# A change to a kernel

A Trainium2 kernel in Tile. Each change is traced through the code before it is run; then its result is given, and at the end why.

## The inputs

From the reference program:

~~~python
D_MODEL = 1024
BATCH = 1
SEQ = 128
DEPTH = 1
DEC_BATCH = 1
DEC_SEQ = 512
PAST_LEN = 128
F32 = jnp.float32
GRID_W = 64
DA_HEADS = 4
DA_HEAD_DIM = 64
DA_WIDTH = DA_HEADS * 2 * DA_HEAD_DIM
ROPE_PAIRS_PER_AXIS = DA_HEAD_DIM // 4
ROPE_BASE = 10000.0
Q_BLOCK = 128
RW_HEADS = 8
RW_HEAD_DIM = 64
RW_WIDTH = RW_HEADS * RW_HEAD_DIM
DECAY_LORA = 64
AAA_LORA = 64
GATE_LORA = 128
RW_COLS = 3 * RW_WIDTH + DECAY_LORA + AAA_LORA + GATE_LORA
RW_LNX_EPS = 64e-5
N_IN = 3 * DA_WIDTH + RW_COLS + 2 * D_MODEL
D_FF = 2816
CONV_W = 3
LN_EPS = 1e-5
ALPHA = (2.0 * DEPTH) ** 0.25
BETA = (8.0 * DEPTH) ** -0.25
kernel_name = 'hybrid_diffattn_birwkv7_prefix_dit_step'
_drawn_inputs = setup_inputs
def setup_inputs(seed: int = 0) -> dict:
    key = jax.random.key(seed)
    ks = iter(jax.random.split(key, 48))
    def nrm(shape, scale):
        return scale * jax.random.normal(next(ks), shape, F32)
    L = DEPTH
    D = D_MODEL
    return {
        'x_prompt': nrm((BATCH, SEQ, D), 1.0),
        'x_sample': nrm((DEC_BATCH, DEC_SEQ, D), 1.0),
        'cache_k': nrm((DEC_BATCH, L, PAST_LEN, DA_HEADS, 2, DA_HEAD_DIM), 1.0),
        'cache_v': nrm((DEC_BATCH, L, PAST_LEN, DA_HEADS, 2 * DA_HEAD_DIM), 1.0),
        'state_rwkv': nrm((DEC_BATCH, L, 2, RW_HEADS, RW_HEAD_DIM, RW_HEAD_DIM), 0.1),
        'c': nrm((DEC_BATCH, D), 1.0),
        'c_ctx': nrm((D,), 1.0),
        'w_ada': nrm((L, D, 6 * D), D ** -0.5),
        'b_ada': nrm((L, 6 * D), 0.02),
        'w_in': nrm((L, D, N_IN), D ** -0.5),
        'rw_mu': jax.random.uniform(next(ks), (L, 2, RW_COLS), F32, 0.0, 0.5),
        'rw_w0': nrm((L, 2, RW_WIDTH), 0.5),
        'rw_w_up': nrm((L, 2, DECAY_LORA, RW_WIDTH), 0.5 * DECAY_LORA ** -0.5),
        'rw_a0': nrm((L, 2, RW_WIDTH), 0.3),
        'rw_a_up': nrm((L, 2, AAA_LORA, RW_WIDTH), AAA_LORA ** -0.5),
        'rw_g_up': nrm((L, GATE_LORA, RW_WIDTH), GATE_LORA ** -0.5),
        'rw_k_k': 0.85 + nrm((L, RW_WIDTH), 0.05),
        'rw_k_a': 1.0 + nrm((L, RW_WIDTH), 0.05),
        'rw_r_k': nrm((L, RW_HEADS, RW_HEAD_DIM), 0.1),
        'rw_lnx_g': 1.0 + nrm((L, RW_WIDTH), 0.05),
        'rw_lnx_b': nrm((L, RW_WIDTH), 0.02),
        'da_lambda': nrm((L, 4, DA_HEAD_DIM), 0.1),
        'da_subln_g': 1.0 + nrm((L, 2 * DA_HEAD_DIM), 0.05),
        'w_o_attn': nrm((L, DA_WIDTH, D), DA_WIDTH ** -0.5),
        'w_o_rwkv': nrm((L, RW_WIDTH, D), RW_WIDTH ** -0.5),
        'w_out': nrm((L, D, D), BETA * D ** -0.5),
        'ln1_g': 1.0 + nrm((L, D), 0.05),
        'ln1_b': nrm((L, D), 0.02),
        'w_up': nrm((L, D, 2 * D_FF), D ** -0.5),
        'conv_w': nrm((L, CONV_W, D_FF), CONV_W ** -0.5),
        'conv_b': nrm((L, D_FF), 0.02),
        'w_down': nrm((L, D_FF, D), BETA * D_FF ** -0.5),
        'ln2_g': 1.0 + nrm((L, D), 0.05),
        'ln2_b': nrm((L, D), 0.02),
    }
def setup_inputs(seed=0):
    import zlib
    import numpy as np
    out = dict(_drawn_inputs(seed))
    spreads = {}
    factors = {'state_rwkv': 8.0,
     'rw_lnx_g': 8.0,
     'rw_lnx_b': 48.707,
     'da_lambda': 2.856,
     'da_subln_g': 8.0,
     'ln1_b': 2.996,
     'conv_b': 8.0,
     'ln2_b': 2.844}
    for name, (base, spread) in spreads.items():
        noise = np.random.default_rng([zlib.crc32(name.encode()), seed]).standard_normal(out[name].shape)
        drawn = base * np.exp(spread * noise) if base else spread * noise
        out[name] = __import__('jax').numpy.asarray(drawn.astype(out[name].dtype))
    for name, factor in factors.items():
        out[name] = (out[name] * factor).astype(out[name].dtype)
    return out
~~~

## The kernel

This version passes the check below. Parts that the changes do not touch are left out, as marked.

~~~python
import math
from contextlib import ExitStack
import numpy as np
import concourse.bass as bass
import concourse.tile as tile
from concourse import mybir
from concourse.masks import make_identity
from concourse._compat import with_exitstack
F32 = mybir.dt.float32
F32R = mybir.dt.float32r
AF = mybir.ActivationFunctionType
ALU = mybir.AluOpType
AX = mybir.AxisListType
PSUM = bass.MemoryType.PSUM
P = 128
TP, TS, T = 128, 512, 640
D = 1024
KB = D // P
DFF = 2816
# ... lines 20 to 25 left out
NCH = 10
CH = 64
# ... lines 28 to 41 left out
UPB = 1
# ... lines 43 to 60 left out
def tile_layer(ctx, tc, x_prompt, x_sample, cache_k, cache_v, state_rwkv, c, c_ctx, w_ada, b_ada, w_in,
# ... lines 62 to 66 left out
    def chain(prev, bi):
        if prev is not None:
            tc.add_manual_dep(bi.ins, prev.ins.name,
# ... lines 70 to 72 left out
    const = ctx.enter_context(tc.tile_pool(name="const", bufs=1))
    wpool = ctx.enter_context(tc.tile_pool(name="wpool", bufs=2))
    psD = ctx.enter_context(tc.tile_pool(name="psD", bufs=2, space=PSUM))
    ident = const.tile([P, P], F32, name="ident")
# ... lines 77 to 100 left out
        ps = pool.tile([P, 512], F32, name="ps_v", **kw)
# ... lines 102 to 109 left out
    def ada_steps(c0, n, load, ps, small):
        prev = [None]
        wd = n // 4
        bank = [ps]
        def step(kb):
            wa = load(w_ada[kb * P:(kb + 1) * P, c0:c0 + n])
            if bank[0] is None:
                bank[0] = psD.tile([P, 512], F32, name="ps_d")
            elif callable(bank[0]):
                bank[0] = bank[0]()
            ps = bank[0]
            for j in range(4):
                prev[0] = chain(prev[0], nc.tensor.matmul(ps[32 * j:32 * j + 32, 0:wd], s32[:, kb, :], wa[:, j * wd:(j + 1) * wd],
                                start=kb == 0, stop=kb == KB - 1))
# ... lines 124 to 149 left out
    def load_w(src, kb, ncol=P, lo_eng=None, pin=lambda i: i):
# ... lines 151 to 162 left out
    def pq(bi):
        if order[0]:
            order[1] = chain(order[1], bi)
        return bi
    def dense(*args):
        for _ in dense_steps(*args):
            pass
    def dense_steps(slabs, kb, xh, xl, evac, extra=0, new=None):
        pss = [None, None]
        for s0, n, wh, wl in slabs:
            for hf in range(2):
                sl = slice(hf * (HALF + extra), extra + (hf + 1) * HALF)
# ... lines 175 to 177 left out
                for k in range(n):
                    g = s0 + k
                    for z, (w, x) in enumerate(((wh, xh), (wh, xl), (wl, xh))):
                        pq(nc.tensor.matmul(pd, w[:, k, :], x[:, g, sl], start=g == 0 and z == 0, stop=g == kb - 1 and z == 2))
                        if k < n - 1 or z < 2 or s0 + n < kb:
                            yield 1
                if s0 + n == kb:
                    evac(hf, pd)
                    yield 1
    def split(hi, lo, src, lo_eng=None):
        nc.scalar.copy(out=hi, in_=src)
        (lo_eng or nc.vector).tensor_tensor(out=lo, in0=src, in1=hi.bitcast(F32), op=ALU.subtract)
# ... lines 190 to 199 left out
    hpool = h_ctx.enter_context(tc.tile_pool(name="hpool", bufs=1, side="right"))
    hh = hpool.tile([P, KB, 2 + T], F32R, name="hh")
    hl = hpool.tile([P, KB, 2 + T], F32R, name="hl")
    def project_in(w, evac, scale=1.0, new=None):
        def ev(hf, pd):
            if hf == 0:
                ev.bs = const.tile([P, 2], F32, name="bs", tag="bs", bufs=2)
                nc.vector.tensor_scalar(out=ev.bs, in0=pd[:, 0:2], scalar1=scale, scalar2=None, op0=ALU.mult)
                evac(slice(0, TP), pd[:, 2:2 + TP], ev.bs[:, 0:1])
                evac(slice(TP, HALF), pd[:, 2 + TP:2 + HALF], ev.bs[:, 1:2])
            else:
                evac(slice(HALF, T), pd, ev.bs[:, 1:2])
        yield from dense_steps(w, KB, hh, hl, ev, 2, new)
    W_RW = 1536
    psR = mixin.enter_context(tc.tile_pool(name="psR", bufs=1, space=PSUM))
    def bank(pool, tag, bufs=1):
        return pool.tile([P, 512], F32, name="ps_" + tag, tag=tag, bufs=bufs)
    cb = mixin.enter_context(tc.tile_pool(name="cb", bufs=1))
    mk = cb.tile([P, 2, P], F32, name="mk")
    nc.sync.dma_start(out=mk, in_=masks.rearrange("d p n -> p d n"))
    bl = cb.tile([P, 2, P], F32, name="bl")
    nc.sync.dma_start(out=bl, in_=blocks.rearrange("d p n -> p d n"))
    bones, cmat = bl[:, 0, :], bl[:, 1, :]
    scm = cb.tile([P, NCH, 65], mybir.dt.bfloat16, name="scm")
    nc.gpsimd.memset(scm, 1.0)
    nc.gpsimd.memset(scm[:, :, 0:1], 0.0)
    raw = [cb.tile([P, 644], F32, name=f"raw{i}") for i in range(2)]
    for rt in raw:
# ... lines 228 to 233 stand in the diff
        shb = sp.tile([P, 512], F32, name="shb")
        sh = sp.tile([P, KB, 32], F32, name="sh")
        shh, shl = (sp.tile([P, KB, 32], F32R, name=n_) for n_ in ("shh", "shl"))
        v0 = load_vecs(vecs0, 256, sp, nc.scalar)
        wfh, wfl = (sp.tile([P, KB, 4, P], F32R, name=n_) for n_ in ("wfh", "wfl"))
        wab = [sp.tile([P, KB, 256], F32, name=f"wa{q}") for q in range(6)]
        def load_first(b, blk):
            for s0 in (0, SLAB):
                ws = wst[2 * (b % 2) + s0 // SLAB]
                nc.sync.dma_start(out=ws, in_=w_in[s0 * P:(s0 + SLAB) * P, W_RW + blk * P:W_RW + (blk + 1) * P].rearrange("(k p) n -> p k n", p=P))
# ... lines 244 to 248 left out
        def ada1(ps, was, turned, dst, bias):
            n = len(was)
            prev = None
            for q, wa in enumerate(was):
                for k in range(4):
                    for j in range(4):
                        kb = 4 * (j // 2) + k
                        prev = chain(prev, pq(nc.tensor.matmul(ps[32 * j:32 * j + 32, q * P:(q + 1) * P], s32[:, kb, :],
                                     wa[:, kb, (j % 2) * P:(j % 2 + 1) * P], start=k == 0, stop=k == 3)))
            adas = sp.tile([P, n * P], F32, name="adas", tag=f"adas{n}", bufs=2 if n == 1 else 1)
            nc.scalar.copy(out=adas, in_=ps[:, 0:n * P])
            for q in range(n):
                pq(nc.tensor.transpose(out=turned[:, q * P:(q + 1) * P], in_=adas[:, q * P:(q + 1) * P], identity=ident))
            mt = turned.rearrange("p (q y j r) -> p y q j r", y=2, j=2, r=32)
            d4, b4 = dst.rearrange("p (q j) v -> p q j v", j=2), bias.rearrange("p (q j) -> p q j", j=2)
            for q in range(n):
                nc.vector.tensor_tensor(out=d4[:, q], in0=mt[:, 0, q, :, 0:2], in1=b4[:, q].unsqueeze(2).broadcast_to([P, 2, 2]), op=ALU.add)
                nc.vector.tensor_tensor(out=d4[:, q], in0=mt[:, 1, q, :, 0:2], in1=d4[:, q], op=ALU.add)
        def first_dense(b, pss, kbs):
            for hf in range(2):
                sl = slice(2 + hf * HALF, 2 + (hf + 1) * HALF)
                for kb in kbs:
                    for z, (w, x) in enumerate(((wfh, hh), (wfh, hl), (wfl, hh))):
                        pq(nc.tensor.matmul(pss[hf][:, 0:HALF], w[:, kb, b, :], x[:, kb, sl], start=kb == 0 and z == 0, stop=kb == KB - 1 and z == 2))
# ... lines 273 to 276 left out
        cv = vec("cc", 0, 16)
        nc.scalar.activation(out=sil, in_=cv, func=AF.Tanh, scale=0.5)
# ... lines 279 to 282 left out
        pss = [[psD.tile([P, 512], F32, name="ps_d") for _ in range(2)], [bank(psR, "m", 2) for _ in range(2)]]
        for q in range(4):
# ... lines 285 to 290 left out
            for k2 in range(2):
                kb = 2 * q + k2
                px, pe = bank(psR, "ch", 2), ps[:, (2 + k2) * P:(3 + k2) * P]
                for b in range(5):
                    pq(nc.tensor.transpose(out=px[:, b * P:(b + 1) * P] if b < 4 else pe, in_=xt[:, b, k2 * P:(k2 + 1) * P], identity=ident))
                for o, n, src, v in ((0, P, px[:, 0:P], 0), (P, 3 * P, px[:, P:4 * P], 1), (4 * P, P, pe, 1)):
                    hi, lo = (x[:, kb, 2 + o:2 + o + n] for x in (hh, hl))
# ... lines 298 to 309 left out
        ps, ps2 = (psS.tile([P, 512], F32, name="ps_ada", tag="ada") for _ in range(2))
# ... lines 311 to 315 left out
        ps = psS.tile([P, 512], F32, name="ps_ada", tag="ada")
# ... lines 317 to 321 left out
        nc.scalar.copy(out=shb[0:32, :], in_=ps[0:32, :])
        ps = psS.tile([P, 512], F32, name="ps_ada", tag="ada")
# ... lines 324 to 344 left out
    def token_shift(blk, out, pool, first=None, new=None):
# ... lines 346 to 352 left out
        elif first > 1:
            ps = firsts[first - 2]
            for v, cols, src in ((0, slice(0, TP), ps[0][:, 0:TP]), (1, slice(TP, HALF), ps[0][:, TP:HALF]), (1, slice(HALF, T), ps[1][:, 0:HALF])):
                evac(cols, src, bias0[:, first, v:v + 1])
        tmp = pool.tile([P, 650], F32, name="shtmp", tag="f", bufs=FB)[:, 0:642]
        nc.scalar.activation(out=tmp, in_=rt[:, 1:643], func=AF.Copy, scale=cmu[:, blk:blk + 1])
# ... lines 359 to 370 left out
    def pull(n):
        for _ in range(n):
            if next(flow[0], None) is None:
                while later:
                    later.pop(0)[1]()
                return False
            for x in later:
                x[0] -= 1
            while later and later[0][0] <= 0:
                later.pop(0)[1]()
        return True
    def side(n=1):
        while sides and n:
            n -= 1
            if next(sides[0], None) is None:
                del sides[0]
    def need(i, key):
        while key not in R[i] and pull(1):
            pass
    order[0] = True
    rwctx = ExitStack()
    FB = 8
    rp = rwctx.enter_context(tc.tile_pool(name="rp", bufs=1, reuse_waits="tile"))
    def ft(name, w=T):
        return rp.tile([P, 650], F32, name=name, tag="f", bufs=FB)[:, 0:w]
    lwf = ft("lwf")
    for _ in token_shift(12, lwf, rp, 0):
        pass
    nc.scalar.activation(out=lwf[0:64, :], in_=lwf[0:64, :], func=AF.Tanh)
    for x, o in ((xw, 0), (xa, 64)):
        here, there = slice(o, o + 64), slice(64 - o, 128 - o)
        nc.scalar.copy(out=x[here, :], in_=lwf[here, :])
        nc.vector.tensor_copy(out=x[there, :], in_=x[here, :])
        nc.vector.tensor_tensor(out=lw[here, :], in0=lwf[here, :], in1=x[here, :].bitcast(F32), op=ALU.subtract)
    for _ in token_shift(13, sg, rp, 1):
        pass
    nc.scalar.activation(out=sg, in_=sg, func=AF.Tanh, scale=0.5)
    nc.vector.tensor_scalar(out=sg, in0=sg, scalar1=0.5, scalar2=0.5, op0=ALU.mult, op1=ALU.add)
    R = [dict() for _ in range(4)]
    def rw_a(i):
        cs = slice(i * P, (i + 1) * P)
        upw = cb.tile([P, 2, P], F32, name="upw", tag="upw", bufs=1)
        nc.sync.dma_start(out=upw[0:64], in_=rw_w_up[:, :, cs].rearrange("d k n -> k d n"))
        nc.sync.dma_start(out=upw[64:128], in_=rw_a_up[:, :, cs].rearrange("d k n -> k d n"))
        ups_ = rp.tile([P, 2, 2, P], F32R, name="ups", tag="ups", bufs=UPB)
        for z, o in ((0, 0), (1, 64)):
# ... lines 417 to 430 stand in the diff
        yield from token_shift(8 + i, v, rp, None, newx())
        R[i].update(v_in=1)
    def rsqrt_heads(x, op, floor):
        ps = bank(psR, "m", 2)
        for b in range(5):
            pq(nc.tensor.matmul(ps[:, 2 * b:2 * b + 2], x[:, b * P:(b + 1) * P], bones[:, 0:P:64], start=True, stop=True))
        rn = rp.tile([P, 5, 2], F32, name="rn", tag="rn", bufs=2)
        nc.vector.tensor_scalar(out=rn, in0=ps[:, 0:10].rearrange("p (b e) -> p b e", e=2), scalar1=floor, scalar2=None, op0=op)
        for b0, b1 in RNB:
            nc.gpsimd.tensor_tensor(out=rn[:, b0:b1], in0=rn[:, b0:b1], in1=mhalf.unsqueeze(2).broadcast_to([P, b1 - b0, 2]), op=ALU.pow)
        return rn
    def spread(rn):
        rx = ft("rx").rearrange("p (b m) -> p b m", m=P)
        for b0, b1 in RNB:
            (nc.scalar.copy if RXA == 1 else nc.gpsimd.tensor_copy if RXA == 2 else nc.vector.tensor_copy)(
                out=rx[:, b0:b1].rearrange("p b (e m) -> p b e m", e=2), in_=rn[:, b0:b1].unsqueeze(3).broadcast_to([P, b1 - b0, 2, CH]))
        for hf in range(2):
            ps = bank(psR, "m", 2)
            for t0, n, b, o in ((0, 128, 0, 0), (128, 128, 1, 0), (256, 64, 2, 0), (0, 64, 2, 64), (64, 128, 3, 0), (192, 128, 4, 0))[3 * hf:3 * hf + 3]:
                pq(nc.tensor.matmul(ps[:, t0:t0 + n], rx[:, b, :], ident[:, o:o + n], start=True, stop=True))
            yield ps
    PE_ = [nc.vector if ch == "v" else nc.gpsimd for ch in PRE]
    def rw_b(i):
        r, kr, v, upw = (R[i][k] for k in ("r", "kr", "v", "upw"))
# ... lines 455 to 460 stand in the diff
        for hf, ps in enumerate(spread(rn)):
            sl = slice(hf * HALF, (hf + 1) * HALF)
            nc.vector.scalar_tensor_tensor(out=kk[:, sl], in0=kr[:, sl], scalar=vec("kk", i), in1=ps[:, 0:HALF], op0=ALU.mult, op1=ALU.mult)
            yield 1
        AR = [rp.tile([P, NCH, 2, CH], F32, name=f"AR{d}", tag=f"ar{d}", bufs=2) for d in range(2)]
        BK = [rp.tile([P, NCH, 2, CH], F32, name=f"BK{d}", tag="bk", bufs=2) for d in range(2)]
        gs = rp.tile([P, 2, 12], F32, name="gs", tag="gs", bufs=2)
        nc.gpsimd.memset(gs, 0.0)
        kfs = []
        r3, kk3 = (t.rearrange("p (c s) -> p c s", s=CH) for t in (r, kk))
        for d in range(2):
            ld = rp.tile([P, NCH, 65], F32, name="ld", tag="f", bufs=FB)
            ta = ft("ta")
            for hf in range(2):
                sl = slice(hf * HALF, (hf + 1) * HALF)
                ps = bank(psR, "m", 2)
                pq(nc.tensor.matmul(ps[:, 0:HALF], upw[:, 0, d, :], xw[:, sl], start=True, stop=False))
                pq(nc.tensor.matmul(ps[:, 0:HALF], upw[0:64, 0, d, :], lw[0:64, sl], start=False, stop=True))
                nc.scalar.activation(out=ld[:, 5 * hf:5 * hf + 5, 1:65], in_=ps[:, 0:HALF].rearrange("p (c s) -> p c s", s=CH), func=AF.Tanh, scale=0.5, bias=hw0[:, 4 * d + i:4 * d + i + 1])
                ps = bank(psR, "m", 2)
                pq(nc.tensor.matmul(ps[:, 0:HALF], upw[:, 1, d, :], xa[:, sl], start=True, stop=False))
                pq(nc.tensor.matmul(ps[:, 0:HALF], upw[64:128, 1, d, :], lw[64:128, sl], start=False, stop=True))
                nc.scalar.activation(out=ta[:, sl], in_=ps[:, 0:HALF], func=AF.Tanh, scale=0.5, bias=ha0[:, 4 * d + i:4 * d + i + 1])
                yield 1
# ... lines 485 to 487 left out
            yield 1
# ... lines 489 to 491 left out
            yield 1
            mid, tot = E[:, :, 32], E[:, :, 64]
            tm = rp.tile([P, NCH], F32, name="tm", tag="tm", bufs=2)
            nc.vector.tensor_tensor(out=tm, in0=tot, in1=mid, op=ALU.subtract)
            if d == 0:
                nc.vector.tensor_tensor(out=gs[:, 0, 0:9], in0=tm[:, 0:9], in1=E[:, 1:10, 32], op=ALU.add)
                nc.vector.tensor_copy(out=gs[:, 0, 1:2], in_=tm[:, 1:2])
                nc.vector.tensor_copy(out=gs[:, 0, 10:11], in_=E[:, 2, 32:33])
            else:
                nc.vector.tensor_tensor(out=gs[:, 1, 1:10], in0=E[:, 1:10, 32], in1=tm[:, 0:9], op=ALU.add)
                nc.vector.tensor_copy(out=gs[:, 1, 0:1], in_=E[:, 0, 32:33])
                nc.vector.tensor_copy(out=gs[:, 1, 10:11], in_=tm[:, 9:10])
            md = rp.tile([P, NCH], F32, name="md", tag="md", bufs=2)
            nc.vector.tensor_copy(out=md, in_=mid)
            Ec = E
            PE_[0].tensor_tensor(out=Ec, in0=E, in1=md.unsqueeze(2).broadcast_to([P, NCH, 65]), op=ALU.subtract)
            yield 1
            big = rp.tile([P, NCH, 65], F32, name="big", tag="f", bufs=FB)
            sgn = 1.0 if d == 0 else -1.0
            inc = slice(1, 65) if d == 0 else slice(0, 64)
            exc = slice(0, 64) if d == 0 else slice(1, 65)
            nc.scalar.activation(out=big, in_=Ec, func=AF.Exp, scale=sgn)
            inv = Ec[:, :, inc]
            nc.scalar.activation(out=inv, in_=inv, func=AF.Exp, scale=-sgn)
            yield 1
            rev = slice(None, None, 1 if d == 0 else -1)
            PE_[1].tensor_tensor(out=AR[d][:, :, 0, rev], in0=kk3, in1=big[:, :, exc], op=ALU.mult)
            PE_[2].tensor_tensor(out=AR[d][:, :, 1, :], in0=r3, in1=big[:, :, inc], op=ALU.mult)
            yield 1
            nb = BK[d][:, :, 0, rev]
            nc.vector.scalar_tensor_tensor(out=nb, in0=ta.rearrange("p (c s) -> p c s", s=CH), scalar=1.0, in1=kk3, op0=ALU.add, op1=ALU.mult)
            yield 1
            nc.vector.scalar_tensor_tensor(out=nb, in0=nb, scalar=-0.5, in1=inv, op0=ALU.mult, op1=ALU.mult)
            yield 1
            nc.vector.tensor_scalar(out=ta, in0=ta, scalar1=hka[:, i:i + 1], scalar2=hka1[:, i:i + 1], op0=ALU.mult, op1=ALU.add)
            kf = ta
            PE_[3].tensor_tensor(out=kf, in0=kr, in1=ta, op=ALU.mult)
            yield 1
            kfs.append(kf)
            nc.vector.tensor_tensor(out=BK[d][:, :, 1, rev], in0=kf.rearrange("p (c s) -> p c s", s=CH), in1=inv, op=ALU.mult)
            yield 1
        nc.scalar.activation(out=gs, in_=gs, func=AF.Exp)
        bon = kfs[0]
        PE_[4].tensor_tensor(out=bon, in0=kfs[0], in1=kfs[1], op=ALU.add)
        nc.vector.scalar_tensor_tensor(out=bon, in0=bon, scalar=vec("rk", i), in1=r, op0=ALU.mult, op1=ALU.mult)
        vrev = ft("vrev")
        nc.scalar.copy(out=vrev.rearrange("p (c s) -> p c s", s=CH), in_=v.rearrange("p (c s) -> p c s", s=CH)[:, :, ::-1])
# ... lines 539 to 545 stand in the diff
            prev = None
            for q in range(4):
                d, cc = (4 * j + q) // NCH, (4 * j + q) % NCH
# ... lines 549 to 555 stand in the diff
                if d0 == d1:
                    nc.vector.tensor_tensor(out=MS[:, q0:q0 + 4, :], in0=ps.rearrange("p (c s) -> p c s", s=P),
                                            in1=mk[:, d0:d0 + 1, :].broadcast_to([P, 4, P]), op=ALU.mult)
                else:
# ... lines 560 to 566 stand in the diff
        R[i].update(UV=UV)
        for d, src in ((0, v), (1, vrev)):
            for p0, n in ((0, 4), (4, 1)):
                ps = bank(psR, "m", 2)
                for q in range(n):
                    pq(nc.tensor.transpose(out=ps[:, q * P:(q + 1) * P], in_=src[:, (p0 + q) * P:(p0 + q + 1) * P], identity=ident))
                for par in range(2):
                    nc.scalar.copy(
                        out=UV[64:128, :, d, 2 * p0 + par:2 * (p0 + n):2, :].rearrange("p e c s -> p c e s"),
                        in_=ps[64 * par:64 * par + 64, 0:n * P].rearrange("p (c e s) -> p c e s", e=2, s=CH))
                yield 1
        BT = rp.tile([P, 2 * NCH, P], F32, name="BT", tag="bt")
        R[i].update(BT=BT)
        for g in range(5):
            ps = bank(psR, "m", 2)
            for q in range(4):
                dc = g * 4 + q
                pq(nc.tensor.transpose(out=ps[:, q * P:(q + 1) * P], in_=BK[dc // NCH][:, dc % NCH, :, :], identity=ident))
            nc.scalar.copy(out=BT[:, g * 4:g * 4 + 4, :], in_=ps.rearrange("p (c s) -> p c s", s=P))
            yield 1
        UVf = UV.rearrange("p e d c s -> p e (d c) s")
        for g in range(3):
            n = 8 if g < 2 else 4
            ps = bank(psR, "m", 2)
            for q in range(n):
                for e in range(2):
                    pq(nc.tensor.matmul(ps[64 * e:64 * e + 64, q * 64:q * 64 + 64], MS[64:128, e * 20 + g * 8 + q, 0:64],
                                        UVf[64:128, e, g * 8 + q, :], start=True, stop=True))
            for e in range(2):
                nc.scalar.copy(out=UVf[0:64, e, g * 8:g * 8 + n, :], in_=ps[64 * e:64 * e + 64, 0:n * 64].rearrange("p (k s) -> p k s", s=CH))
            yield 1
        R[i].update(d_in=1)
    def rw_i(i):
        MS = R[i]["MS"]
        X = rp.tile([104, 32, 32], F32, name="X", tag="st")
        tmp = rp.tile([104, 256], F32, name="tmpx", tag="tmpx")
        nc.gpsimd.memset(X[32:64], 0.0)
        prev = None
        for y in range(2):
            ps = bank(psR, "m", 2).rearrange("p (t s) -> p t s", s=32)
            for t in range(16):
# ... lines 608 to 616 stand in the diff
            n = 31 - j
            tv = tmp[:, 0:j * n].rearrange("p (t r) -> p t r", r=j)
            nc.vector.tensor_tensor(out=tv, in0=X[:, j:j + 1, 0:j].broadcast_to([104, n, j]),
# ... lines 620 to 626 stand in the diff
        for y in (1, 0):
            ps = bank(psR, "m", 2)
            for u in (3, 2, 1, 0):
                c0 = 128 * (4 * y + u)
                prev = chain(prev, pq(nc.tensor.transpose(out=ps[:, 104 * u:104 * u + 104], in_=Xf[:, c0:c0 + 128], identity=ident[0:104, 0:104])))
            for q in range(4):
                for b in range(2):
                    t0 = 32 * b + 16 * y + q
# ... lines 635 to 646 stand in the diff
            g, sl = ix % 4, ix // 4
            pq(nc.tensor.matmul(ps[32 * g:32 * g + 32, sl * 32:sl * 32 + 32], MS[0:32, ix, 32:64], Y11[:, ix, :], start=True, stop=True))
# ... lines 649 to 655 stand in the diff
            pq(nc.tensor.matmul(ps[32 * g:32 * g + 32, sl * 32:sl * 32 + 32], Vt[32:64, ix, :], MS[32:64, ix, 32:64], start=True, stop=True))
        for g in range(4):
# ... lines 658 to 718 stand in the diff
            pq(nc.tensor.transpose(out=ps[0:64, d * P:(d + 1) * P], in_=FS[:, d, :], identity=ident))
        nc.scalar.copy(out=fo, in_=ps[0:64, 0:256].rearrange("p (d k) -> p d k", d=2))
        for d in range(2):
            nc.sync.dma_start(out=new_s[d, 2 * i:2 * i + 2].rearrange("e v k -> v e k"), in_=fo[:, d, :].rearrange("p (e k) -> p e k", e=2))
# ... lines 723 to 728 stand in the diff
            vals = [(d, cc, 0) for cc in range(c0, c0 + n) for d in range(2)]
            states = [(d, cc, 1) for cc in range(c0, c0 + n) for d in range(2) if (d, cc) not in ((0, 0), (1, 1))]
            todo = vals + states
            prev = None
            for z, (d, cc, kind) in enumerate(todo):
                for e in range(2):
                    hs = slice(64 * e, 64 * e + 64)
# ... lines 736 to 742 stand in the diff
        for hf in range(2):
            sl = slice(hf * HALF, (hf + 1) * HALF)
            ps = bank(psR, "m", 2)
# ... lines 746 to 751 stand in the diff
            yield 1
        for hf, ps in enumerate(spread(rn)):
            sl = slice(hf * HALF, (hf + 1) * HALF)
            nc.vector.tensor_tensor(out=yc[:, sl], in0=yc[:, sl], in1=ps[:, 0:HALF], op=ALU.mult)
            yield 1
        for hf in range(2):
            sl = slice(hf * HALF, (hf + 1) * HALF)
            ps = bank(psR, "m", 2)
            pq(nc.tensor.matmul(ps[:, 0:HALF], bones, bon[:, sl], start=True, stop=True))
            nc.vector.tensor_tensor(out=v[:, sl], in0=ps[:, 0:HALF], in1=v[:, sl], op=ALU.mult)
            yield 1
        nc.vector.scalar_tensor_tensor(out=yc, in0=yc, scalar=vec("lxg", i), in1=v, op0=ALU.mult, op1=ALU.add)
        for hf in range(2):
            sl = slice(hf * HALF, (hf + 1) * HALF)
            ps = bank(psR, "m", 2)
            pq(nc.tensor.matmul(ps[:, 0:HALF], gup, sg[:, sl], start=True, stop=True))
            nc.vector.scalar_tensor_tensor(out=yc[:, sl], in0=yc[:, sl], scalar=vec("lxb", i), in1=ps[:, 0:HALF], op0=ALU.add, op1=ALU.mult)
            yield 1
        nc.sync.dma_start(out=yr_dram[i], in_=yc)
    fctx = ExitStack()
    OB = 4
    AQ = nc.scalar
    PQ = nc.sync
    fl = fctx.enter_context(tc.tile_pool(name="fill", bufs=1, side="right", reuse_waits="tile"))
    rope = fl.tile([P, 2, 72], F32, name="rope")
    nc.sync.dma_start(out=rope, in_=rope_t.rearrange("a p n -> p a n"))
    def turn(eng, x, a):
        x3 = x.rearrange("p (y x) -> p y x", x=64)
        eng.tensor_tensor(out=x3, in0=x3, in1=rope[:, a, 0:8].unsqueeze(2).broadcast_to([P, 8, 64]), op=ALU.mult)
        eng.tensor_tensor(out=x3, in0=x3, in1=rope[:, a, 8:72].unsqueeze(1).broadcast_to([P, 8, 64]), op=ALU.mult)
    def values(n4):
# ... lines 783 to 786 left out
        def turned():
            vs = fl.tile([P, 5, P], F32, name="vs", tag="o", bufs=OB)
            for z0, nz in ((0, 4), (4, 1)):
                ps = new()
                for z in range(nz):
                    pq(nc.tensor.transpose(out=ps[:, z * P:(z + 1) * P], in_=vt[:, (z0 + z) * P:(z0 + z + 1) * P], identity=ident))
                nc.vector.tensor_copy(out=vs[:, z0:z0 + nz, :], in_=ps[:, 0:nz * P].rearrange("p (b n) -> p b n", n=P))
            AQ.dma_start(out=v_dram[n4].rearrange("b p n -> p b n"), in_=vs)
            AQ.dma_start(out=new_v[:, n4 * P:(n4 + 1) * P], in_=vs[:, 0, :])
        yield from project_in(load_w(w_in[:, 1024 + n4 * P:1024 + (n4 + 1) * P], KB), evac, new=new)
        behind(14, turned)
    def qk(h, col, out, scale, new):
        w = load_w(w_in[:, col:col + P], KB)
        def evac(cols, pd, bias):
            nc.scalar.activation(out=out[:, cols], in_=pd, func=AF.Identity, scale=scale, bias=bias)
        yield from project_in(w, evac, scale, new)
# ... lines 803 to 808 left out
    def qk_head(h):
        def ot(name, dt=F32):
            return fl.tile([P, T], dt, name=name, tag="o", bufs=OB)
        for z, (col, scale) in enumerate(((h * P, 0.125), (512 + h * P, 1.0))):
            t_ = ot("qkt")
            new = newx()
            dst = qk_dram[z, h]
# ... lines 816 to 818 left out
            yield from qk(h, col, t_, scale, new)
            if z == 1:
                def turned(ck=ck, t_=t_, dst=dst, new=new):
                    ps = new()
                    pq(nc.tensor.transpose(out=ps[:, 0:P], in_=ck[:, 0:P], identity=ident))
                    pq(nc.tensor.transpose(out=ps[:, P:2 * P], in_=t_[:, 0:P], identity=ident))
                    nc.vector.tensor_copy(out=ck[:, P:3 * P], in_=ps[:, 0:2 * P])
                    AQ.dma_start(out=new_k[:, h * P:(h + 1) * P], in_=ck[:, 2 * P:3 * P])
                    co = ck.bitcast(F32R)
                    split(co[:, 3 * P:4 * P], co[:, 4 * P:5 * P], ck[:, P:2 * P], nc.gpsimd)
                    for y in range(2):
                        nc.sync.dma_start(out=dst[y, :, T:T + P], in_=ck[:, (3 + y) * P:(4 + y) * P])
                    stored(t_, dst)
                behind(14, turned)
            else:
                stored(t_, dst)
    def stored(t_, dst):
        hi = fl.tile([P, T], F32R, name="qkh", tag="o", bufs=OB)
        split(hi, t_.bitcast(F32R), t_, nc.gpsimd)
        AQ.dma_start(out=dst[0, :, 0:T], in_=hi.bitcast(F32))
        PQ.dma_start(out=dst[1, :, 0:T], in_=t_)
    g_dram = tc.dram_tile([2, KB, P, T], F32, name="g_dram")
    qk_dram = tc.dram_tile([2, 4, 2, P, T + P], F32, name="qk_dram")
    def gate(br, n):
        tg = fl.tile([P, T], F32, name="tg", tag="o", bufs=OB)
        col = 3328 + br * D + n * P
        def ev_g(cols, pd, bias):
            nc.scalar.activation(out=tg[:, cols], in_=pd, func=AF.Tanh, scale=0.5, bias=bias)
        yield from project_in(load_w(w_in[:, col:col + P], KB), ev_g, 0.5, newx())
        AQ.dma_start(out=g_dram[br, n], in_=tg)
    xctx = ExitStack()
    vals, heads_, gates = ([lambda z=z: values(z) for z in range(4)], [lambda z=z: qk_head(z) for z in range(4)],
                           [lambda z=z: gate(1 - z // 8, z % 8) for z in range(16)])
    pairs_ = [lambda i=i: rw_a(i) for i in range(4)]
# ... lines 853 to 858 stand in the diff
        if i:
            rw_e(i - 1)
        rw_c(i)
        need(i, "v_in")
        sides.append(rw_d(i))
        if i:
            sides.append(rw_f(i - 1))
        rw_i(i)
        if i < 3:
            need(i + 1, "rk_in")
            sides.append(rw_b(i + 1))
        rw_m(i)
        while sides:
            side()
            pull(3)
    rw_e(3)
    pull(12)
    for _ in rw_f(3):
        pull(8)
    while pull(1):
# ... lines 879 to 902 left out
    ps = abank("T")
# ... lines 904 to 906 left out
    def load_head(h):
        qs, kh, kl = [], [], []
        for m in range(2):
            rows = slice(64 * m, 64 * m + 64)
# ... lines 911 to 951 left out
        ps = T2[:, P:2 * P]
# ... lines 953 to 1009 left out
    opool = op_ctx.enter_context(tc.tile_pool(name="opool", bufs=1, side="right", reuse_waits="tile"))
    oph, opl = (opool.tile([P, 7, 4, HALF], F32R, name=f"op{x}") for x in "hl")
    mpool_ctx = ExitStack()
    mpool = mpool_ctx.enter_context(tc.tile_pool(name="mpool", bufs=1, side="right", reuse_waits="tile"))
    mh = mpool.tile([P, KB, T], F32R, name="mh")
    ml = mpool.tile([P, KB, T], F32R, name="ml")
    with tc.tile_pool(name="yp", bufs=2, reuse_waits="tile") as yp:
# ... lines 1017 to 1051 left out
    def load_up(j, pool):
# ... lines 1053 to 1058 left out
        for q in range(4):
            k0, c0 = 4 * (q % 2), DFF * (q // 2)
# ... lines 1061 to 1063 left out
    with tc.tile_pool(name="p_out", bufs=1, reuse_waits="tile") as po:
# ... lines 1065 to 1099 left out
        po2 = ada_ctx.enter_context(tc.tile_pool(name="p_out2", bufs=1, reuse_waits="tile"))
        zs = slice(512, 1024)
        wo = []
        for k in range(KB):
            ws = wpool.tile([P, 512], F32, name="ws", tag="ws", bufs=3)
            pin(nc.sync.dma_start(out=ws, in_=w_out[k * P:(k + 1) * P, zs]))
            hi, lo = ((po if k < 4 else po2).tile([P, 512], F32R, name=f"{n_}{k}") for n_ in ("woh", "wol"))
# ... lines 1107 to 1109 left out
        for t5 in range(5):
# ... lines 1111 to 1119 left out
            for k0 in (0, 4):
# ... lines 1121 to 1123 left out
                for k in range(4):
                    if k in (EVA if t5 < 4 else EVZ):
                        nc.scalar.activation(out=hf[:, k0 + k, :], in_=pt[:, k * P:(k + 1) * P], func=AF.Identity,
                                             scale=sc2[:, 0, k0 + k, v:v + 1], bias=sc2[:, 1, k0 + k, v:v + 1])
# ... lines 1128 to 1141 left out
    with tc.tile_pool(name="mlp", bufs=2, reuse_waits="tile") as mp:
# ... lines 1143 to 1173 left out
        def ffn_block(j):
# ... lines 1175 to 1192 left out
            def put(h, other, ps):
                for dst, sl in halves(h):
                    x0, x1 = (other[:, sl], ps[:, sl]) if sl.start == 0 else (five(other[:, sl]), five(ps[:, sl]))
                    nc.vector.tensor_tensor(out=dst, in0=x0, in1=x1, op=ALU.add)
# ... lines 1197 to 1201 left out
            pq = product(5, 5)
# ... lines 1203 to 1251 left out
        gs = {}
# ... lines 1253 to 1260 left out
        for j0, n in zip(starts, groups):
# ... lines 1262 to 1285 left out
            ep = op_ctx.enter_context(tc.tile_pool(name="ep", bufs=1, side="right", reuse_waits="tile"))
# ... lines 1287 to 1346 left out
    for i, (shape, _) in enumerate(_OUTS):
# ... lines 1348 to 1352 left out
~~~

## The check

Each version is built for the chip and then run in the instruction-level simulator with its race detector on. The run must end, and the outputs must be finite and agree with the reference within bounds. A version can fail by a data race, a semaphore race, a deadlock, NaN or inf, wrong values, a read of memory that it has not written, or a refusal by the build. The simulator fills memory that was never written with NaN and refuses most reads of bytes that still belong to an earlier tile. Tile gives a tile its slot at its first write; tiles of one tag take their slots in the order in which the code first writes them, while other ready work may be reordered; a deadlock over slots is found when the kernel is built.

## Change 1, to the kernel above

~~~diff
--- before.py
+++ after.py
@@ -228,6 +228,8 @@
         nc.gpsimd.memset(rt, 0.0)
     lw, xw, xa = (cb.tile([P, T], F32R, name=n_) for n_ in ("lw", "xw", "xa"))
     sg = cb.tile([P, T], F32, name="sg")
+    eye2 = cb.tile([P, CH], F32, name="eye2")
+    nc.gpsimd.tensor_tensor(out=eye2, in0=ident[:, 0:64], in1=ident[:, 64:128], op=ALU.add)
     with tc.tile_pool(name="start", bufs=1) as sp, tc.tile_pool(name="psS", bufs=2, space=PSUM) as psS:
         xts = [sp.tile([P, 5, 256], F32, name=f"xt{q}") for q in range(4)]
         wst = [sp.tile([P, SLAB, P], F32, name=f"wst{q}") for q in range(4)]
@@ -417,14 +419,9 @@
             here, there = slice(o, o + 64), slice(64 - o, 128 - o)
             nc.scalar.copy(out=ups_[here, z], in_=upw[here])
             nc.gpsimd.tensor_tensor(out=ups_[there, z], in0=upw[here], in1=ups_[here, z].bitcast(F32), op=ALU.subtract)
-        gup = cb.tile([P, P], F32, name="gup", tag="gup", bufs=2)
-        nc.sync.dma_start(out=gup, in_=rw_g_up[:, cs])
-        st_in = cb.tile([64, 2, 2, 64], F32, name="st_in", tag="st_in", bufs=2)
-        for d in range(2):
-            nc.sync.dma_start(out=st_in[:, d], in_=state_rwkv[d, 2 * i:2 * i + 2].rearrange("h v k -> v h k"))
         r, kr = (rp.tile([P, T], F32, name=n_, tag="rk", bufs=2) for n_ in ("r", "kr"))
         v = rp.tile([P, T], F32, name="v", tag="v", bufs=2)
-        R[i].update(r=r, kr=kr, v=v, upw=ups_, gup=gup, st_in=st_in)
+        R[i].update(r=r, kr=kr, v=v, upw=ups_)
         yield from token_shift(4 + i, kr, rp, 2 if i == 0 else None, None if i == 0 else newx())
         yield from token_shift(i, r, rp, 3 if i == 0 else None, None if i == 0 else newx())
         R[i].update(rk_in=1)
@@ -455,6 +452,7 @@
         kk = ft("kk")
         nc.scalar.activation(out=kk, in_=kr, func=AF.Square, scale=vec("kk", i))
         yield 1
+        yield 1
         rn = rsqrt_heads(kk, ALU.max, 1e-24)
         for _ in range(4):
             yield 1
@@ -539,7 +537,10 @@
         R[i].update(AR=AR, BK=BK, gs=gs, bon=bon, vrev=vrev)
         yield 1
     def rw_c(i):
-        AR, BK, v, vrev = (R[i][k] for k in ("AR", "BK", "v", "vrev"))
+        AR, BK = (R[i][k] for k in ("AR", "BK"))
+        st_in = cb.tile([64, 2, 2, 64], F32, name="st_in", tag="st_in", bufs=1)
+        for d in range(2):
+            nc.sync.dma_start(out=st_in[:, d], in_=state_rwkv[d, 2 * i:2 * i + 2].rearrange("h v k -> v h k"))
         MS = rp.tile([P, 4 * NCH, P], F32, name="MS", tag="ms")
         for j in range(5):
             pss = [bank(psR, "m", 2), bank(psR, "ch", 2)]
@@ -549,7 +550,7 @@
                 for e in range(2):
                     hs = slice(64 * e, 64 * e + 64)
                     prev = chain(prev, pq(nc.tensor.matmul(pss[e][:, q * P:(q + 1) * P], BK[d][hs, cc, :, :], AR[d][hs, cc, :, :], start=True, stop=True)))
-            pull(4)
+            pull(5)
             d0, d1 = 4 * j // NCH, (4 * j + 3) // NCH
             for e, ps in enumerate(pss):
                 q0 = e * 20 + 4 * j
@@ -560,7 +561,7 @@
                     nc.vector.tensor_tensor(out=MS[:, q0:q0 + 4, :].rearrange("p (d c) s -> p d c s", d=2),
                                             in0=ps.rearrange("p (d c s) -> p d c s", d=2, s=P),
                                             in1=mk.unsqueeze(2).broadcast_to([P, 2, 2, P]), op=ALU.mult)
-        R[i].update(MS=MS)
+        R[i].update(MS=MS, st_in=st_in)
     def rw_d(i):
         BK, v, vrev, MS = (R[i][k] for k in ("BK", "v", "vrev", "MS"))
         UV = rp.tile([P, 2, 2, NCH, CH], F32, name="UV", tag="uv")
@@ -608,9 +609,10 @@
                 for b in range(2):
                     rows = slice(32 * b, 32 * b + 32)
                     prev = chain(prev, pq(nc.tensor.matmul(ps[64 * b:64 * b + 40, t, :], MS[rows, :, 32 * b + 16 * y + t], ident[rows, rows], start=True, stop=True)))
+                if t % 8 == 7:
+                    pull(6)
             for b in range(2):
                 (nc.scalar.copy if b else nc.vector.tensor_copy)(out=X[64 * b:64 * b + 40, 16 * y:16 * y + 16, :], in_=ps[64 * b:64 * b + 40])
-        pull(8)
         Xf = X.rearrange("p t s -> p (t s)")
         nc.vector.memset(Xf[:, ::33], 1.0)
         for j in range(1, 31):
@@ -620,7 +622,7 @@
                                     in1=X[:, j + 1:32, j:j + 1].broadcast_to([104, n, j]), op=ALU.mult)
             nc.vector.tensor_tensor(out=X[:, j + 1:32, 0:j], in0=X[:, j + 1:32, 0:j], in1=tv, op=ALU.add)
             side()
-            pull(5)
+            pull(4)
         while "d_in" not in R[i]:
             side()
             pull(4)
@@ -635,12 +637,12 @@
                     (nc.scalar.copy if b else nc.vector.tensor_copy)(
                         out=MS[32 * b:32 * b + 32, :, t0:t0 + 13:4],
                         in_=ps[32 * q:32 * q + 32, 0:416].rearrange("p (u r) -> p r u", u=4)[:, 64 * b:64 * b + 40, :])
-        pull(10)
+        pull(16)
     def rw_m(i):
         AR, BT, UV, gs, st_in, MS = (R[i][k] for k in ("AR", "BT", "UV", "gs", "st_in", "MS"))
         Y11 = rp.tile([32, 40, 32], F32, name="Y11", tag="bk", bufs=2)
         nc.vector.transpose(out=Y11, in_=MS[0:32, :, 0:32])
-        pull(10)
+        pull(14)
         Vt = rp.tile([64, 40, 32], F32, name="Vt", tag="bk", bufs=2)
         ps = bank(psR, "m", 2)
         for ix in range(40):
@@ -649,7 +651,7 @@
         for g in range(4):
             (nc.scalar.copy if g % 2 else nc.vector.tensor_copy)(
                 out=Vt[32:64, g::4, :], in_=ps[32 * g:32 * g + 32, 0:320].rearrange("p (c s) -> p c s", s=32))
-        pull(8)
+        pull(12)
         ps = bank(psR, "m", 2)
         for ix in range(40):
             g, sl = ix % 4, ix // 4
@@ -658,61 +660,92 @@
             (nc.scalar.copy if g % 2 else nc.vector.tensor_copy)(
                 out=MS[0:32, g::4, 32:64], in_=ps[32 * g:32 * g + 32, 0:320].rearrange("p (c s) -> p c s", s=32))
         ST = rp.tile([P, 2, NCH, CH], F32, name="ST", tag="st")
+        FS = rp.tile([P, 2, CH], F32, name="FS", tag="fs")
         ps = bank(psR, "m", 2)
         for d in range(2):
             pq(nc.tensor.transpose(out=ps[:, d * 64:d * 64 + 64], in_=st_in[:, d, :, :], identity=ident[0:64, 0:64]))
             nc.vector.tensor_scalar(out=ST[:, d, 2 if d == 0 else 9, :], in0=ps[:, d * 64:d * 64 + 64],
                                     scalar1=gs[:, d, 10:11], scalar2=None, op0=ALU.mult)
-        pull(6)
-        FS = rp.tile([P, 2, CH], F32, name="FS", tag="fs")
-        UVf = UV.rearrange("p e d c s -> p e (d c) s")
-        def gap():
-            side()
-            pull(7)
-        def step(ins, rs, state, last):
+        groups_ = [[(0, c) for c in range(2, 6)], [(1, c) for c in range(6, 10)], [(0, c) for c in range(6, 10)],
+                   [(1, c) for c in range(2, 6)], [(0, 0), (0, 1), (1, 0), (1, 1)]]
+        at, qq = {}, {}
+        def turned(g):
+            ps = bank(psR, "m", 2)
+            for q, (d, cc) in enumerate(groups_[g]):
+                pq(nc.tensor.transpose(out=ps[0:64, q * P:(q + 1) * P], in_=AR[d][:, cc, 0, :], identity=ident))
+            at[g] = rp.tile([64, 4, P], F32, name="AT", tag="at")
+            return lambda: nc.scalar.copy(out=at[g], in_=ps[0:64].rearrange("p (q f) -> p q f", f=P))
+        def solved(g):
             ps = bank(psR, "ch", 2)
-            r1, pu, pst = (ps[:, 128 * q:128 * q + 128] for q in range(3))
-            if state:
-                for k, (d, cc) in enumerate(ins):
+            for q, (d, cc) in enumerate(groups_[g]):
+                for z in range(2):
                     for e in range(2):
-                        pq(nc.tensor.matmul(r1[64 * e:64 * e + 64, k * 64:k * 64 + 64], AR[d][64 * e:64 * e + 64, cc, 0, :],
-                                         ST[64 * e:64 * e + 64, d, cc, :], start=True, stop=True))
-                R1 = rp.tile([64, 2, 2, CH], F32, name="R1", tag="r1", bufs=2)
+                        rhs = UV[0:64, e, d, cc, :] if z else at[g][:, q, 64 * e:64 * e + 64]
+                        pq(nc.tensor.matmul(ps[64 * e:64 * e + 64, 256 * z + 64 * q:256 * z + 64 * q + 64], MS[0:64, e * 20 + d * NCH + cc, 0:64],
+                                            rhs, start=True, stop=True))
+            qq[g] = rp.tile([64, 2, 4, CH], F32, name="QQ", tag="qq")
+            ds = groups_[g][0][0], groups_[g][-1][0]
+            c0 = groups_[g][0][1]
+            for e in range(2):
+                src = ps[64 * e:64 * e + 64]
+                (nc.scalar.copy if e else nc.vector.tensor_copy)(out=qq[g][:, e], in_=src[:, 0:256].rearrange("p (q f) -> p q f", f=CH))
+                if ds[0] == ds[1]:
+                    dst, sv = UV[0:64, e, ds[0], c0:c0 + 4, :], src[:, 256:512].rearrange("p (q f) -> p q f", f=CH)
+                else:
+                    dst, sv = UV[0:64, e, :, 0:2, :], src[:, 256:512].rearrange("p (d q f) -> p d q f", d=2, f=CH)
+                (nc.vector.tensor_copy if e else nc.scalar.copy)(out=dst, in_=sv)
+        def joined(g):
+            ps, pc = bank(psR, "m", 2), bank(psR, "ch", 2)
+            for q, (d, cc) in enumerate(groups_[g]):
+                for z in range(2):
+                    for e in range(2):
+                        rhs = MS[0:64, e * 20 + d * NCH + cc, 64:128] if z else BT[0:64, d * NCH + cc, 64 * e:64 * e + 64]
+                        pq(nc.tensor.matmul(ps[64 * e:64 * e + 64, 256 * z + 64 * q:256 * z + 64 * q + 64], qq[g][:, e, q, :], rhs, start=True, stop=True))
+            for q, (d, cc) in enumerate(groups_[g]):
                 for e in range(2):
-                    nc.vector.tensor_tensor(out=R1[:, e], in0=UVf[0:64, e, rs, :], op=ALU.add,
-                                            in1=r1[64 * e:64 * e + 64, :].rearrange("p (k s) -> p k s", s=CH))
-                gap()
-            for k, (d, cc) in enumerate(ins):
+                    pq(nc.tensor.matmul(pc[64 * e:64 * e + 64, 64 * q:64 * q + 64], BT[:, d * NCH + cc, 64 * e:64 * e + 64], UV[:, e, d, cc, :],
+                                        start=True, stop=True))
+            c0 = groups_[g][0][1]
+            for d, q0, n in ((groups_[g][0][0], 0, 4),) if g < 4 else ((0, 0, 2), (1, 2, 2)):
+                for z in range(2):
+                    nc.vector.tensor_tensor(out=AR[d][:, c0:c0 + n, z, :], in0=ps[:, 256 * z + 64 * q0:256 * z + 64 * (q0 + n)].rearrange("p (q f) -> p q f", f=CH), op=ALU.add,
+                                            in1=AR[d][:, c0:c0 + n, 1, :] if z else eye2.unsqueeze(1).broadcast_to([P, n, CH]))
+            if g == 4:
+                for q, dst in ((0, ST[:, 0, 1, :]), (1, FS[:, 0, :]), (2, FS[:, 1, :]), (3, ST[:, 1, 0, :])):
+                    d, cc = groups_[g][q]
+                    nc.scalar.activation(out=dst, in_=pc[:, 64 * q:64 * q + 64], func=AF.Copy, scale=gs[:, d, cc:cc + 1])
+            else:
+                d = groups_[g][0][0]
+                lo, hi = (2, 9) if d == 0 else (3, 10)
+                a, b = max(c0, lo), min(c0 + 4, hi)
+                nc.vector.tensor_tensor(out=ST[:, d, a + 1 - 2 * d:b + 1 - 2 * d, :], in0=pc[:, 64 * (a - c0):64 * (b - c0)].rearrange("p (q f) -> p q f", f=CH),
+                                        in1=gs[:, d, a:b].unsqueeze(2).broadcast_to([P, b - a, CH]), op=ALU.mult)
+        def step(ins):
+            ps = bank(psR, "ch", 2)
+            for k, (d, cc, dst) in enumerate(ins):
                 for e in range(2):
-                    ix = e * 20 + d * NCH + cc
-                    pq(nc.tensor.matmul(pu[64 * e:64 * e + 64, k * 64:k * 64 + 64], MS[0:64, ix, 0:64],
-                                     R1[:, e, k, :] if state else UV[0:64, e, d, cc, :], start=True, stop=True))
-            for e in range(2):
-                (nc.scalar.copy if e else nc.vector.tensor_copy)(
-                    out=UVf[0:64, e, rs, :], in_=pu[64 * e:64 * e + 64, :].rearrange("p (k s) -> p k s", s=CH))
-            gap()
-            if last is None:
-                return
-            for k, (d, cc) in enumerate(ins):
-                for e in range(2):
-                    pq(nc.tensor.matmul(pst[64 * e:64 * e + 64, k * 64:k * 64 + 64], BT[:, d * NCH + cc, 64 * e:64 * e + 64],
-                                     UV[:, e, d, cc, :], start=True, stop=True))
-            for k, (d, cc) in enumerate(ins):
-                dst = FS[:, d, :] if last else ST[:, d, cc + 1 - 2 * d, :]
-                src = pst[:, k * 64:k * 64 + 64]
-                g = gs[:, d, cc:cc + 1]
-                if not state:
-                    nc.vector.tensor_scalar(out=dst, in0=src, scalar1=g, scalar2=None, op0=ALU.mult)
-                else:
-                    S0g = rp.tile([P, CH], F32, name="S0g", tag="s0g", bufs=3)
-                    nc.scalar.activation(out=S0g, in_=ST[:, d, cc, :], func=AF.Copy, scale=g)
-                    nc.vector.scalar_tensor_tensor(out=dst, in0=src, scalar=g, in1=S0g, op0=ALU.mult, op1=ALU.add)
-            gap()
-        need(i, "v_in")
-        for s in range(8):
-            step([(0, 2 + s), (1, 9 - s)], slice(2 + s, 20 - s, 17 - 2 * s), True, None if s == 7 else False)
-            if s < 2:
-                step([(0, s), (1, 1 - s)], slice(s, 12 - s, 11 - 2 * s), s == 1, s == 1)
+                    hs = slice(64 * e, 64 * e + 64)
+                    pq(nc.tensor.matmul(ps[hs, k * 64:k * 64 + 64], AR[d][hs, cc, 0, :], ST[hs, d, cc, :], start=True, stop=True))
+            for k, (d, cc, dst) in enumerate(ins):
+                nc.vector.scalar_tensor_tensor(out=dst, in0=ps[:, k * 64:k * 64 + 64], scalar=gs[:, d, cc:cc + 1], in1=dst, op0=ALU.mult, op1=ALU.add)
+        for v in range(10):
+            put = turned(0 if v == 0 else v) if v < 5 and v != 1 else None
+            if v == 0:
+                put()
+                pull(10)
+                put = turned(1)
+            if 1 <= v <= 5:
+                joined(v - 1)
+            if v < 5:
+                solved(v)
+            if put:
+                put()
+            if v > 2:
+                s = v - 3
+                step([(d, cc, ST[:, d, cc + 1 - 2 * d, :]) for d, cc in ((0, 2 + s), (1, 9 - s))] +
+                     ([(0, 1, FS[:, 0, :]), (1, 0, FS[:, 1, :])] if v == 7 else []))
+            side(3)
+            pull(14)
         ps = bank(psR, "m", 2)
         fo = rp.tile([64, 2, P], F32, name="fo", tag="tmpx")
         for d in range(2):
@@ -723,6 +756,8 @@
         R[i].update(UV=UV, ST=ST)
     def rw_e(i):
         AR, MS, UV, ST = (R[i][k] for k in ("AR", "MS", "UV", "ST"))
+        gup = cb.tile([P, P], F32, name="gup", tag="gup", bufs=1)
+        nc.sync.dma_start(out=gup, in_=rw_g_up[:, i * P:(i + 1) * P])
         y = ft("y")
         for c0, n in ((0, 2), (2, 8)):
             ps = bank(psR, "m", 2)
@@ -736,7 +771,7 @@
                     w, x = (ST[hs, d, cc, :], AR[d][hs, cc, 1, :]) if kind else (UV[:, e, d, cc, :], MS[:, e * 20 + d * NCH + cc, 64:128])
                     prev = chain(prev, pq(nc.tensor.matmul(ps[hs, (cc - c0) * 64:(cc - c0) * 64 + 64], w, x, start=z == 0, stop=z == len(todo) - 1)))
             nc.scalar.copy(out=y[:, c0 * 64:(c0 + n) * 64], in_=ps[:, 0:n * 64])
-        R[i].update(y=y)
+        R[i].update(y=y, gup=gup)
     def rw_f(i):
         v, bon, gup, y = (R[i][k] for k in ("v", "bon", "gup", "y"))
         yc, sd = ft("yc"), ft("sd")
@@ -746,6 +781,8 @@
             pq(nc.tensor.matmul(ps[:, 0:HALF], cmat, y[:, sl], start=True, stop=True))
             nc.vector.tensor_copy(out=yc[:, sl], in_=ps[:, 0:HALF])
             nc.scalar.activation(out=sd[:, sl], in_=ps[:, 0:HALF], func=AF.Square, scale=0.125)
+            yield 1
+        for _ in range(2):
             yield 1
         rn = rsqrt_heads(sd, ALU.add, LNX_EPS)
         for _ in range(4):
@@ -853,6 +890,7 @@
     works = [pairs_[0]] + vals[0:3] + [pairs_[1], vals[3]] + heads_[0:2] + [pairs_[2]] + heads_[2:4] + gates[0:1] + [pairs_[3]] + gates[1:]
     flow[0] = (x for f in works for x in f())
     need(0, "rk_in")
+    pull(44)
     for _ in rw_b(0):
         pull(3)
     for i in range(4):
~~~

### Trace

1. Hunks in order.
- `eye2` is added: tile [128,64] in `cb`, written by GpSimd from two halves of `ident`.
- `rw_a` loses `gup` (bufs 2) and `st_in` (bufs 2).
- `rw_b` gains one `yield 1` before `rsqrt_heads`.
- `rw_c` loads `st_in` with bufs 1 and drops the unused `v` and `vrev`; its pull count changes.
- `rw_i` changes pull counts and places.
- `rw_m` replaces its serial steps by `turned`, `solved`, `joined` and `step`. New tags are `at` and `qq` (one slot each, the pool default); tags `r1` and `s0g` go. PSUM tags stay `m` and `ch`.
- `rw_e` loads `gup` with bufs 1 and `rw_f` gains yields.
- The main body gains `pull(44)`.

2. `eye2`: both inputs and the output lie in SBUF, which GpSimd may touch. Row p holds 1 in column p mod 64, so it is an identity for each half of the partitions. Its reader is `eye2.unsqueeze(1).broadcast_to([P, n, CH])` on VectorE, whose other input is in PSUM. One PSUM tensor input is allowed. The write comes long before, in the setup.

3. Space per partition. Added: `eye2` 256 bytes, `AT` 4·128·4 = 2048, `QQ` 2·4·64·4 = 2048, total 4352. Removed: one `gup` 512, one `st_in` 1024, two `R1` 2048, three `S0g` 768, total 4352. The sum is unchanged, in unpadded bytes.

4. Do the moved loads precede their readers? `rw_c` stores `st_in` into `R[i]`, and `rw_m(i)`, called later in the same iteration, reads it. `rw_e(i)` stores `gup`, and `rw_f(i)` is created after `rw_e(i)`: `sides.append(rw_f(i - 1))` follows `rw_e(i - 1)`, and the last `rw_f(3)` follows `rw_e(3)`. With one slot, `gup` of pair i is first written in `rw_e(i)`, after the main loop's `while sides:` has drained `rw_f(i-1)`. `need(i, "v_in")` inside `rw_m` is gone, but the main body calls it before `rw_d`. `v` as a loop variable in `rw_m` is local and hides no array used there.

5. Does the algebra of `joined` hold? `solved` writes the inverse applied to the transposed A into `qq`, and to the state-free part into `UV[0:64]`. `joined` turns `AR[d][:, cc, 0, :]` into identity plus a correction and adds a correction to `AR[d][:, cc, 1, :]`. `rw_e` then multiplies `AR[...,1,:]` by `ST`, and `UV` by `MS`, which is consistent with a split into a state-free and a state part. Chunks (0,0) and (1,1) have zero states, and `rw_e` skips them.

6. `ST` ranges. Group 0 (d=0, c0=2): a=2, b=6, so `ST[:,0,3:7]`. Group 1 (d=1, c0=6): a=6, b=10, so 5:9. Group 2 (d=0, c0=6): b=9, so 7:10. Group 3 (d=1, c0=2): a=3, so 2:5. The seeds are slots 2 and 9. `step` at v=3 handles s=0: destinations `ST[0,3]` and `ST[1,8]`, both already written by `joined(0)` and `joined(1)`. At v=9, s=6: sources 8 and 3, destinations 9 and 2, both written. At v=7 the extra pairs read `ST[0,1]` and `ST[1,0]` and update `FS`, all written by `joined(4)` at v=5. These indices close.

7. PSUM: in `solved` the columns run to 256·1 + 64·3 + 64 = 512, one bank. Every product has `start=True` and is a single matmul, so a cleared has-written bit of a neighbour costs nothing; the Trainium skill's PSUM page states that `first_mm` clears bits and not data. At v=2 tag `m` holds the bank of `turned` and the bank of `joined`; tag `ch` holds those of `joined` and `solved`. Two slots each suffice, because no pull or side comes between them.

8. Is `at[g]` filled before `solved(g)` reads it? `turned(g)` transposes into PSUM, makes the tile `at[g] = rp.tile([64, 4, P], F32, name="AT", tag="at")` and only returns a lambda; the sole write is `nc.scalar.copy(out=at[g], ...)` inside that lambda. `solved(g)` reads `at[g][:, q, 64 * e:64 * e + 64]` for z=0.
- v=0: `put = turned(0 if v == 0 else v)` gives group 0; `put()` writes `at[0]`; `put = turned(1)`; `solved(0)` reads `at[0]`; the trailing `if put: put()` writes `at[1]`. Correct, and the single slot passes to `at[1]` after the reads of `at[0]`.
- v=1: the condition `v != 1` gives None; `joined(0)`; `solved(1)` reads `at[1]`. Correct.
- v=2: `put = turned(2)`; `joined(1)`; `solved(2)` reads `at[2]`; only then `put()` writes `at[2]`.
At v=2 the read stands before the only write.

9. Could something else have written `at[2]`? A lagging scheme would call `turned(v + 1)` in trip v, but the expression yields `turned(2)` at v=2 and `turned(3)` at v=3. The dictionary entry exists, so Python raises no KeyError, but the tile is new and has no writer in code order before `solved(2)`. Dependencies follow that order: the later copy is ordered after the matmul as a write after a read, so no reordering can repair it. The same happens for groups 3 and 4.

10. What does the read meet? Tag `at` has one slot, which last held `at[1]`. The tile `at[2]` has had no write, so it owns no slot when the matmul needs its address. The matmul therefore reads a tile that was never written, or bytes of the earlier one. A builder refusal or a stall over the slot is conceivable, since the writer waits for the reader; the printed lines do not settle how a read before the first write is reported. By its nature it is a read of unwritten memory.

11. Remaining places. `qq` has one slot: `solved(v)` writes after `joined(v-1)` has read, in code order. `pull` counts and extra yields change interleaving; the left-out `pull` callees and `works` details do not bear on the finding. `step` writes `dst` with `in1=dst`, the same addresses in and out, on VectorE.

12. Weighing: the read of `at[2]` before its copy is certain on every schedule and is reached for the first pair, i=0. Nothing earlier in the diff fails. The forecast is a failure as a read of memory not yet written, with a builder refusal or slot deadlock as the lesser alternatives.

Verdict before the run: it reads memory that it has not written, or goes out of bounds (chance of passing: 3 in 100).

### Result

The version read memory that it had not written, or went out of bounds.

~~~text
RuntimeError: Attempt to read data for sbuf tensor AT_2058 (id: 179) accessed memory that's potentially conflicting with
  - AT_1920 (line 676, id: 166)
~~~

## Trying a fix

Step 8 found this fault. The message reads `AT_2058`, a tile of the one-slot tag `at`, while those bytes still belong to `AT_1920`, an earlier tile of that tag. A repair must supply `at[v + 1]` at the end of trip v, as trip 0 already does.

~~~diff
--- before.py
+++ after.py
@@ -730,5 +730,5 @@
                 nc.vector.scalar_tensor_tensor(out=dst, in0=ps[:, k * 64:k * 64 + 64], scalar=gs[:, d, cc:cc + 1], in1=dst, op0=ALU.mult, op1=ALU.add)
         for v in range(10):
-            put = turned(0 if v == 0 else v) if v < 5 and v != 1 else None
+            put = turned(0 if v == 0 else v + 1) if v < 4 else None
             if v == 0:
                 put()
~~~

Trips 1, 2 and 3 now transpose groups 2, 3 and 4, and the closing `put()` fills each one after `solved(v)` has read the previous tile, so one `at` slot suffices. Trip 1 now holds two `m` banks, for `turned(2)` and `joined(0)`, which fits. The groups touch disjoint chunks of `AR`. What stays open is the changed pull counts, which could expose a wrong value hidden so far; a pass is more likely. Chance of passing: 88 in 100.

The patched version passed the check.

The pass confirms that the patch cures the fault: each `AT` tile is filled before its reader, `at[0]` in the same trip and the others one trip ahead. The patched version was not run on a chip. It gives up no part of the change. "A repair must supply `at[v + 1]` at the end of trip v" is too strong: by the code, calling `put()` before `solved(v)` from trip 2 on also orders write before read. The printed lines show no other place to mend.

## Why change 1 failed

The check's stated rule decides the case: most reads of bytes that still belong to an earlier tile are refused, and a tile gets its slot only at its first write. Before the change, `R1` was written by `nc.vector.tensor_tensor` ahead of the matmul that read it, with only `gap()` between and no deferred callback. A chip executing the failing order would feed group 1's transposed data to group 2's products, so its results would be wrong too (not run).

The trace in hindsight. The forecast was right. Step 8 decided it, by running trips 0, 1 and 2. Step 3's sums of 4352 bytes each way, step 6's ranges 3:7, 5:9, 7:10 and 2:5, and step 7's column end at 512 hold. Step 10 left open how the read would be reported, with "A builder refusal or a stall over the slot is conceivable"; the result settles that the read itself was refused. Step 11 set the left-out `pull` callees aside, and the patched version passed with the pull counts unchanged.

To carry over. When a change splits a tile's fill into a deferred callback, run the loop for the first trips and one middle trip, and check that each index's callback has been called before the code that reads that index.
